# A change to a kernel

A Trainium2 kernel in raw Bass for eight cores. Each change is traced through the code before it is run; then its result is given, and at the end why.

## The inputs

From the reference program:

~~~python
D_MODEL = 1024
BATCH = 1
SEQ = 512
DEPTH = 1
MLA_HEADS = 8
MLA_NOPE = 64
MLA_ROPE = 32
MLA_V = 64
MLA_Q_RANK = 384
MLA_KV_RANK = 256
RET_HEADS = 4
RET_DK = 64
RET_DV = 128
RET_CHUNK = 128
FF_DIM = 2816
Q_BLOCK = 128
ROPE_BASE = 10000.0
NORM_EPS = 1e-6
GN_EPS = 1e-6
IN_SIZES = (MLA_Q_RANK, MLA_KV_RANK, MLA_ROPE,
            RET_HEADS * RET_DK, RET_HEADS * RET_DK, RET_HEADS * RET_DV, RET_HEADS * RET_DV,
            D_MODEL, D_MODEL)
IN_WIDTH = sum(IN_SIZES)
kernel_name = "hybrid_mla_retention_gated_macaron"
_drawn_inputs = setup_inputs
def setup_inputs(seed: int = 0) -> dict:
    key = jax.random.key(seed)
    ks = jax.random.split(key, 24)
    f32 = jnp.float32
    def w(k, shape, fan_in):
        return jax.random.normal(k, (DEPTH,) + shape, f32) * (fan_in ** -0.5)
    def gain(k, n):
        return 1.0 + 0.02 * jax.random.normal(k, (DEPTH, n), f32)
    return {
        "x": jax.random.normal(ks[0], (BATCH, SEQ, D_MODEL), f32),
        "positions": jnp.broadcast_to(jnp.arange(SEQ, dtype=jnp.int32), (BATCH, SEQ)),
        "ffn1_pre_w": gain(ks[1], D_MODEL),
        "ffn1_w1": w(ks[2], (D_MODEL, 2 * FF_DIM), D_MODEL),
        "ffn1_w2": w(ks[3], (FF_DIM, D_MODEL), FF_DIM),
        "ffn1_post_w": gain(ks[4], D_MODEL),
        "mix_pre_w": gain(ks[5], D_MODEL),
        "w_in": w(ks[6], (D_MODEL, IN_WIDTH), D_MODEL),
        "mla_q_norm_w": gain(ks[7], MLA_Q_RANK),
        "mla_w_uq": w(ks[8], (MLA_Q_RANK, MLA_HEADS * (MLA_NOPE + MLA_ROPE)), MLA_Q_RANK),
        "mla_kv_norm_w": gain(ks[9], MLA_KV_RANK),
        "mla_w_ukv": w(ks[10], (MLA_KV_RANK, MLA_HEADS * (MLA_NOPE + MLA_V)), MLA_KV_RANK),
        "ret_gn_w": gain(ks[11], RET_HEADS * RET_DV),
        "w_branch_mla": w(ks[12], (MLA_HEADS * MLA_V, D_MODEL), MLA_HEADS * MLA_V),
        "w_branch_ret": w(ks[13], (RET_HEADS * RET_DV, D_MODEL), RET_HEADS * RET_DV),
        "w_out": w(ks[14], (D_MODEL, D_MODEL), D_MODEL),
        "mix_post_w": gain(ks[15], D_MODEL),
        "ffn2_pre_w": gain(ks[16], D_MODEL),
        "ffn2_w1": w(ks[17], (D_MODEL, 2 * FF_DIM), D_MODEL),
        "ffn2_w2": w(ks[18], (FF_DIM, D_MODEL), FF_DIM),
        "ffn2_post_w": gain(ks[19], D_MODEL),
    }
def setup_inputs(seed=0):
    import zlib
    import numpy as np
    out = dict(_drawn_inputs(seed))
    spreads = {}
    factors = {'ffn1_post_w': 3.93,
     'mla_q_norm_w': 8.0,
     'mla_kv_norm_w': 8.0,
     'ret_gn_w': 32.568,
     'mix_post_w': 11.041,
     'ffn2_pre_w': 19.289,
     'ffn2_post_w': 34.744}
    for name, (base, spread) in spreads.items():
        noise = np.random.default_rng([zlib.crc32(name.encode()), seed]).standard_normal(out[name].shape)
        drawn = base * np.exp(spread * noise) if base else spread * noise
        out[name] = __import__('jax').numpy.asarray(drawn.astype(out[name].dtype))
    for name, factor in factors.items():
        out[name] = (out[name] * factor).astype(out[name].dtype)
    return out
~~~

## The kernel

This version passes the check below. Parts that the changes do not touch are left out, as marked.

~~~python
import math
import concourse.bass as bass
from concourse import mybir
F32 = mybir.dt.float32
F32R = mybir.dt.float32r
I32 = mybir.dt.int32
ACT = mybir.ActivationFunctionType
ALU = mybir.AluOpType
AX = mybir.AxisListType
CORES = 8
P = 128
D = 1024
KD = D // P
T = 512
TB = T // P
OWN = T // CORES
# ... lines 17 to 20 left out
QR, KVR = 384, 256
# ... lines 22 to 24 left out
RH, RDK, RDV = 4, 64, 128
# ... lines 26 to 28 left out
HALF = D // 2
HP = HEADS // 2
# ... lines 31 to 35 left out
RING = 4
HALVES = [slice(0, T // 2), slice(T // 2, T)]
KV_UNITS = ["ckv0", "ckv1", "kr", "rk0", "rk1", "rv0", "rv1", "rv2", "rv3", "kn", "v"]
UF1 = 0
UM = UF1 + W1_UNITS + W2_UNITS
U_END = UM + len(KV_UNITS)
UNIT_OF = {name: UM + i for i, name in enumerate(KV_UNITS)}
# ... lines 43 to 49 left out
LEFT = {"p1": "a11", "p2": "a12", "p3": "s4", "p4": "a22", "p5": "s1", "p6": "s2", "p7": "s3"}
# ... lines 51 to 55 left out
SUM_AT_STEP = {name: (e, i) for e, names in SUMS.items() for i, name in enumerate(names)}
WSLOTS, STAGES = 12, 4
LEAD_SUM, LEAD_HI, LEAD_LO = 11, 9, 8
KH = KD // 2
BLOCK = KH * P
# ... lines 61 to 67 stand in the diff
             for k0 in range(0, rows, step)]
_name, _k0, _rows, _width = OWN_UNITS.pop()
OWN_UNITS += [(_name, _k0 + r, 1, _width) for r in range(_rows)]
OWN_UNIT0 = {name: [u[0] for u in OWN_UNITS].index(name) for name, _, _, _ in OWN_PRODUCTS}
OWN_SIZE = 2048
RQ = RH * RDK
CQ0 = (QR + RQ) // 2
# ... lines 75 to 81 stand in the diff
TURN_OF = [SLOT_OF[:n + 1].count(SLOT_OF[n]) for n in range(len(OWN_UNITS))]
PRE1, POST1, PREM, CKV = 0, 1, 3, 5
# ... lines 84 to 90 left out
for _name, _n in (("pre1", KD), ("post1", KD), ("prem", KD), ("qn", NQ), ("kvn", NKV), ("gn", RH),
                  ("pre2", KD), ("eps", 1), ("eps4", 1), ("freq_m", 1), ("sign_m", 1),
                  ("freq_r", 1), ("sign_r", 1), ("half_pi", 1)):
    COLS[_name] = _at
# ... lines 95 to 103 stand in the diff
            ("bm1", 5, 0), ("mT0", 6, 1), ("h1T", 0, 1), ("mT1", 4, 1), ("wo0", 2, 1), ("wo1", 3, 1), ("ssm", 6, 1), ("h2T0", 7, 1), ("h2T1", 1, 1),
# ... lines 105 to 109 left out
READ = {name: sum(r for _, b, r in PRODUCTS[:i + 1] if b == bank) for i, (name, bank, _) in enumerate(PRODUCTS)}
READERS = {name: r for name, _, r in PRODUCTS}
# ... lines 112 to 122 left out
        step = 2.0 ** (-9 - 12 * i)
# ... lines 124 to 127 left out
def build(nc, x, pos, wf1, wfast, wkv, wown, cols, consts, rows, mask, decay, out):
    top = [-(-nc.sbuf_base // 128) * 128]
    def at(name, shape, dt, offset):
        return nc.alloc_sbuf_tensor_at(name, shape, dt, offset=offset)
# ... lines 132 to 135 left out
    raw_at = top[0]
# ... lines 137 to 146 left out
    xh = place("xh", [P, KD, T], F32R)
    xl = place("xl", [P, KD, T], F32R)
    fo = at("fo", [P, KD, T], F32, xh_at)
    sq = [place(f"sq{s}", [P, T], F32) for s in range(2)]
# ... lines 151 to 157 left out
    ones, ident, pair = cst[:, 0:P], cst[:, P:2 * P], cst[:, 2 * P:3 * P]
    gain = place("gain", [P, NCOLS], F32)
    rms = place("rms", [P, TB], F32)
    rcol = place("rcol", [P, TB], F32)
    rscol = place("rscol", [P, TB], F32)
    unread = place("unread", [P, 1], F32)
    (rown, rhalf, qss, qrms, qrec, cqfac, mrms, mrec, hrms, hrec, fss, frms, frec) = [
        place(n, [P, 1], F32) for n in ("rown rhalf qss qrms qrec cqfac mrms mrec hrms hrec fss frms frec").split()]
# ... lines 166 to 185 left out
    hres = at("hres", [P, KD, T], F32, u + 90112)
# ... lines 187 to 193 left out
    wring = [at(f"wring{i}", [P, OWN_SIZE], F32, a) for i, a in enumerate(slot_at)]
    hown = at("hown", [P, HP, 2, OWN], F32, u + 65536)
    ho = at("ho", [P, KD, OWN], F32, u + 67584)
    angle_abs = at("angle_abs", [P, 2, T], F32, u + 69632)
# ... lines 198 to 205 stand in the diff
    rkT = at("rkT", [P, 2, T], F32, u + 81920)
    cos_r = at("cos_r", [P, T], F32, u + 86016)
    sin_r = at("sin_r", [P, T], F32, u + 88064)
    kr = at("kr", [P, T], F32, u + 104448)
# ... lines 210 to 216 left out
    sm = at("sm", [P, HP, T], F32, u + 98304)
    pT = [at(f"pT{i}", [P, 2, TB, P], F32, a) for i, a in enumerate((u + 81920, u + 94208))]
# ... lines 219 to 226 stand in the diff
    oT = at("oT", [P, HP, OWN], F32, raw_at + 7168)
    mg = at("mg", [P, HALF], F32, raw_at + 8192)
# ... lines 229 to 234 left out
    h2T = at("h2T", [P, HP, 2, OWN], F32, xh_at + 26624)
    mp = at("mp", [P, HALF], F32, xh_at + 28672)
# ... lines 237 to 243 stand in the diff
        return gain[:, COLS[name]:COLS[name] + n]
    sems = ("blank_ready first0 first1 first2 first3 first_hi first_lo raw0 raw1 raw2 raw3 cols_landed cst_landed hi_ready "
            "lo_ready unit_used x0 x1 x2 x3 x4 x5 x6 x7 xh_ready xl_ready sq_ready acc_ready col_ready "
            "rms_ready rc_ready dg_ready bc_ready rsb_ready rscol_ready gs_ready silu_ready sgr_ready a_ready "
            "ah_ready al_ready f_copied fs_ready h_ready pos_landed preloaded half_done chain act_chain "
# ... lines 249 to 255 stand in the diff
    sems += [f"bank{b}_read" for b in range(8)] + [f"own{i}" for i in range(SLOTS + len(INPUT_SLOTS))]
    S = {n: nc.alloc_semaphore(n) for n in sems}
    def s3(e, lhs_hi, lhs_lo, rhs_hi, rhs_lo, dst, start, stop):
        e.matmul(dst, lhs_hi, rhs_hi, start=start, stop=False, skip_group_check=True)
        e.matmul(dst, lhs_hi, rhs_lo, start=False, stop=False, skip_group_check=True)
        return e.matmul(dst, lhs_lo, rhs_hi, start=False, stop=stop, skip_group_check=True)
    def bank_free(e, name):
        before = READ[name] - READERS[name]
        if before:
            e.wait_ge(S[f"bank{BANK[name]}_read"], before)
    def made(e, name):
        e.wait_ge(S["made"], MADE[name])
    def frees(ins, name):
        ins.then_inc(S[f"bank{BANK[name]}_read"], 1)
    def was_read(e, name):
        e.wait_ge(S[f"bank{BANK[name]}_read"], READ[name])
    def of(name, rows=slice(0, P), cols=slice(0, T)):
        return psum[rows, BANK[name], cols]
    A, B = slice(0, OWN), slice(OWN, P)
# ... lines 275 to 308 left out
        half, i = {"a21": (0, 0), "a22": (0, 1), "a11": (1, 0), "a12": (1, 1)}[kind]
# ... lines 310 to 316 left out
        dst = wsum[i % WSLOTS][:]
        for half in {"p5": (0,), "p6": (1,), "p7": (0, 1), "p3": (1,)}[p]:
# ... lines 319 to 343 left out
        src = wsum[i % WSLOTS][:] if (p, j) in SUM_AT_STEP else block_of(LEFT[p], j)[0]
# ... lines 345 to 371 left out
        src = normal_half(name) if name[0] == "b" else xcf[name][:]
# ... lines 373 to 377 left out
        src = normal_half(name) if name[0] == "b" else xcf[name][:]
        e.tensor_tensor(xcl[name][:], src, xch[name][:].bitcast(F32), ALU.subtract).then_inc(S["xcl_ready"], 1)
    def region(p, j):
        bank, half = {"p1": (6 + j % 2, 0), "p2": (6 + j % 2, 0), "p6": (j % 2, 1), "p7": (j % 2, 1),
                      "p3": (j % 2, 0), "p4": (2, 0), "p5": (5, 0)}[p]
# ... lines 383 to 388 left out
    def split_hi(e, n0):
        if n0 >= U_END:
            return
        e.wait_ge(S[f"raw{n0 % RING}"], 16 * (n0 // RING + 1))
        if n0 >= RING:
            e.wait_ge(S["unit_used"], n0 - RING + 1)
        if W1_UNITS <= n0 < W1_UNITS + RING:
            e.wait_ge(S["combo_used"], last_step((9, 8, 8, 11)[n0 - W1_UNITS]) + 1)
        e.activation(whi[n0 % RING][:], raw[n0 % RING][:], ACT.Copy).then_inc(S["hi_ready"], 1)
    def split_lo(e, n0):
        if n0 >= U_END:
            return
        e.wait_ge(S["hi_ready"], n0 + 1)
        if W1_UNITS <= n0 < W1_UNITS + RING:
            e.wait_ge(S["combo_used"], last_step((10, 7, 11, 10)[n0 - W1_UNITS]) + 1)
            e.wait_ge(S["combo_lo"], len(STEPS))
        e.tensor_tensor(wlo[n0 % RING][:], raw[n0 % RING][:], whi[n0 % RING][:].bitcast(F32),
                        ALU.subtract).then_inc(S["lo_ready"], 1)
    def tile(n0, k):
        return whi[n0 % RING][:, P * k:P * k + P], wlo[n0 % RING][:, P * k:P * k + P]
# ... lines 409 to 415 left out
    def square(e, n, i, src, cols=slice(0, T)):
        slots = 4 if n in BY_HALVES else 2
        if i >= slots:
            e.wait_ge(S["acc_ready"], AC0[n] + i - slots + 1)
        elif n:
            e.wait_ge(S["col_ready"], n - 1 if n == PREM + 1 else n)
        if i == 2 and n == PREM:
            e.wait_ge(S["al_ready"], NJ)
        e.activation(square_at(n, i)[:, cols], src, ACT.Square).then_inc(S["sq_ready"], 1)
# ... lines 425 to 429 left out
        src = square_at(n, i)[:, t]
# ... lines 431 to 437 left out
    def sum_columns(e, n):
        if n:
            e.wait_ge(S["rms_ready"], n)
        last_sq = square_at(n, CHUNKS[n] - 1)
        sources = [acc, last_sq] if n in AS_IT_IS else [acc]
        e.wait_ge(S["acc_ready"], AC0[n + 1])
        for b in blocks_of(n):
            for i, src in enumerate(sources):
                if src is last_sq and b == blocks_of(n)[0]:
                    e.wait_ge(S["sq_ready"], SQ0[n + 1])
                mm = e.matmul(psum[:, COL, b:b + 1], src[:, P * b:P * b + P], ones[:, 0:1],
                              start=i == 0, stop=i == len(sources) - 1)
        mm.then_inc(S["col_ready"], 1)
    def root(e, n, width, halve=False):
        e.wait_ge(S["col_ready"], n + 1)
        if n:
            e.wait_ge(S["rc_ready"], n)
        c = slice(blocks_of(n)[0], blocks_of(n)[-1] + 1)
        e.activation(rms[:, c], psum[:, COL, c], ACT.Sqrt, bias=g("eps4" if halve else "eps"),
                     scale=(4.0 if halve else 1.0) / width).then_inc(S["rms_ready"], 1)
    def invert(e, n):
        e.wait_ge(S["rms_ready"], n + 1)
        if n:
            e.wait_ge(S["dg_ready"], n)
        c = slice(blocks_of(n)[0], blocks_of(n)[-1] + 1)
        e.reciprocal(rcol[:, c], rms[:, c]).then_inc(S["rc_ready"], 1)
        e.wait_ge(S["rc_ready"], n + 1)
        if n:
            e.wait_ge(S["bc_ready"], n)
        shape = [P, c.stop - c.start, P]
        e.tensor_tensor(dg[:, c, :], ident[:, None, :].broadcast_to(shape), rcol[:, c, None].broadcast_to(shape),
                        ALU.mult).then_inc(S["dg_ready"], 1)
    def broadcast(e, n):
        e.wait_ge(S["dg_ready"], n + 1)
        if n == PREM:
            e.wait_ge(S["fs_ready"], KD)
        elif n in (POST1, PREM + 1, CKV):
            e.wait_ge(S["rsb_ready"], {POST1: 1, PREM + 1: 2, CKV: 3}[n])
        b = SECOND if n == POST1 + 1 else BC
        t = tokens_of(n)
        e.matmul(psum[:, b, t], ones, dg[:].rearrange("p b t -> p (b t)")[:, t], start=True,
                 stop=True).then_inc(S["bc_ready"], 1)
# ... lines 480 to 485 left out
    def keep_rs(e, n):
        e.wait_ge(S["bc_ready"], n + 1)
        if n == PREM:
            e.wait_ge(S["al_ready"], NJ)
        t = tokens_of(n)
        e.activation(rsb[:, t], psum[:, BC, t], ACT.Copy).then_inc(S["rsb_ready"], 1)
    PRE = ("pre1", "prem")
    def entered(s, half, k):
        return k + 1 if s == 0 else KD + KD * half + k + 1
    def enter_act(e, s, k, half=0):
        t = HALVES[half] if s else slice(0, T)
        if s == 0:
            if k == 0:
                e.wait_ge(S["cols_landed"], 16)
            e.wait_ge(S[f"x{k}"], 16)
        else:
            e.wait_ge(S["h_ready"], KD * half + k + 1)
        e.activation((xh if s else xh0)[:, k, t], hres[:, k, t], ACT.Copy, scale=g(PRE[s], k)).then_inc(S["xh_ready"], 1)
        if s and half:
            square(e, PREM + 1, k, hres[:, k, t], t)
    def enter_dve(e, s, k, half=0):
        t = HALVES[half] if s else slice(0, T)
        e.wait_ge(S["xh_ready"], entered(s, half, k))
        e.scalar_tensor_tensor(out=(xl if s else xl0)[:, k, t], in0=hres[:, k, t], scalar=g(PRE[s], k),
                               in1=(xh if s else xh0)[:, k, t].bitcast(F32), op0=ALU.mult, op1=ALU.subtract).then_inc(S["xl_ready"], 1)
    def last_out(e, half):
        t = HALVES[half]
        src = psum[:, 5 - half, t]
        square(e, POST1 + half, KD - 1 if half == 0 else 0, src, t)
        e.activation(fo[:, KD - 1, t], src, ACT.Copy, scale=g("post1", KD - 1)).then_inc(S["f_copied"], 1)
# ... lines 516 to 522 stand in the diff
    with block as block:
        @block.sync
        def _(sp):
            load_piece(sp, 0)
            sp.dma_start(gain[:], cols).then_inc(S["cols_landed"], 16)
# ... lines 528 to 553 left out
            def own(n):
# ... lines 555 to 565 left out
                elif slot == LATENT_SLOT:
                    sp.wait_ge(S["cnl_ready"], NKV)
                    sp.wait_ge(S["rqT_ready"], 2)
                elif slot in RING_SLOTS[::2]:
                    made(sp, "v3")
                else:
# ... lines 572 to 588 stand in the diff
            for i in range(2):
                part = slice(QUARTER * i, QUARTER * (i + 1))
                sp.wait_ge(S["fin_ready"], i + 1)
                sp.dma_start(out[:, part], fin[:, part]).then_inc(S["out_landed"], 16)
            sp.wait_ge(S["out_landed"], 2 * 16)
        @block.tensor
        def _(pe):
            def first_units():
                for k in range(KD):
                    pe.wait_ge(S["lo_ready" if k % 2 else "first_lo"], k // 2 + 1)
                    pe.wait_ge(S["xl_ready"], entered(0, 0, k))
                    for c, dst in enumerate((0, 2, 1, 3)):
                        w = slice(P * c, P * c + P)
                        mm = s3(pe, piece(whi, k)[:, w], piece(wlo, k)[:, w], xh0[:, k, :], xl0[:, k, :],
# ... lines 603 to 629 stand in the diff
                for k in ks:
                    hi, lo = tile(n0, k)
                    mm = s3(pe, hi, lo, (xh if n0 >= UM else xh0)[:, k, :], (xl if n0 >= UM else xl0)[:, k, :],
                            dst, k == 0, k == KD - 1)
                if ks[-1] == KD - 1:
                    mm.then_inc(S["unit_used"], 1)
# ... lines 636 to 697 left out
            for half in range(2):
                t = HALVES[half]
                pe.wait_ge(S["sq_ready"], SQ0[POST1] + KD - 2 + half)
                for j, (n, k, last) in enumerate(tiles_of):
                    if k == 0:
                        pe.wait_ge(S["lo_ready"], n + 1)
                    hi, lo = tile(n, k)
# ... lines 705 to 713 left out
            def project(name, ks=range(KD)):
# ... lines 715 to 733 stand in the diff
                for b in range(TB):
                    if i == 0:
                        bank_free(pe, f"rvb{b}")
                    for kk in range(2):
                        k = 2 * i + kk
                        blk = slice(P * b, P * b + P)
                        w = slice(T * kk, T * kk + T)
# ... lines 741 to 780 stand in the diff
            for rows in (A, B):
                mm = pe.matmul(of("cqT", rows, slice(2 * P, 2 * P + OWN)), cqs[rows, RQ:CQ0], ident[rows, rows],
# ... lines 783 to 795 stand in the diff
                bank_free(pe, f"rs{i}")
# ... lines 797 to 959 left out
        def _(act):
# ... lines 961 to 1069 left out
            for m in range(2, KD - 1):
# ... lines 1071 to 1073 left out
                act.wait_ge(S["unit_used"], u0 + 3)
                f_out(m)
                split_hi(act, u0 + 6)
            preload(act, ACT.Sqrt)
# ... lines 1078 to 1105 stand in the diff
            act.wait_ge(S["rope_args"], 1)
            act.activation(cos_r[:], angle_abs[:, 1, :], ACT.Sin, bias=g("half_pi"), scale=-1.0).then_inc(S["sin_ready"], 1)
            act.activation(sin_r[:], angle[:, 1, :], ACT.Sin, scale=g("sign_r")).then_inc(S["sin_ready"], 1)
            act.wait_ge(S["ho_ready"], 2)
            act.activation(rope_m[64:96, :], angle_abs[64:96, 0, :], ACT.Sin, bias=g("half_pi", rows=slice(64, 96)),
                           scale=-1.0).then_inc(S["sin_ready"], 1)
            act.activation(rope_m[96:P, :], angle[96:P, 0, :], ACT.Sin,
                           scale=g("sign_m", rows=slice(96, P))).then_inc(S["sin_ready"], 1)
            for c in range(NKV):
                was_read(act, f"ckv{c}")
# ... lines 1116 to 1134 stand in the diff
            frees(ins, "cqrq")
            split_hi(act, UNIT_OF["kn"])
# ... lines 1137 to 1154 stand in the diff
            for i in range(HP):
# ... lines 1156 to 1158 left out
            was_read(act, "y")
# ... lines 1160 to 1166 stand in the diff
                frees(act.activation(vtok[:, b, :], of(f"v{b}"), ACT.Copy), f"v{b}")
            scale = 1.0 / math.sqrt(DQK)
# ... lines 1169 to 1228 left out
        def _(dve):
# ... lines 1230 to 1373 left out
            for half in range(2):
                t = HALVES[half]
                for k in range(KD + 2):
                    if k < KD:
                        if k == 0:
                            dve.wait_ge(S["bc_ready"], POST1 + half + 1)
                        dve.tensor_tensor(fo[:, k, t], fo[:, k, t], psum[:, (BC, SECOND)[half], t],
                                          ALU.mult).then_inc(S["fs_ready"], 1)
                    if k >= 2:
                        enter_dve(dve, 1, k - 2, half)
                    if k < KD:
                        if half == 0 and k == 0:
# ... lines 1386 to 1401 stand in the diff
            dve.wait_ge(S["ho_ready"], 2)
# ... lines 1403 to 1411 left out
            link(dve.tensor_tensor(av[0][64:96, :], of("kr", slice(96, P)), rope_m[96:P, :], ALU.mult))
            frees(dve.tensor_tensor(av[1][64:96, :], of("kr", slice(64, 96)), rope_m[64:96, :], ALU.mult), "kr")
# ... lines 1414 to 1416 left out
            def rotate(i):
                name = f"rk{i}"
                used(name)
                dve.wait_ge(S["cos_scaled"], 2)
                if i:
                    dve.wait_ge(S["rk_ready"], i)
                else:
                    dve.wait_ge(S["kr_ready"], 1)
                for q in range(4):
                    src, dst = slice(32 * (q ^ 1), 32 * (q ^ 1) + 32), slice(32 * q, 32 * q + 32)
                    ins = dve.tensor_tensor(av[0][dst, :], of(name, src), sin_r[src, :], ALU.mult)
                link(ins)
                frees(dve.tensor_tensor(av[1][:], of(name), cos_r[:], ALU.mult), name)
# ... lines 1430 to 1440 stand in the diff
            for c in range(NKV):
# ... lines 1442 to 1453 left out
            for q in range(4):
                src, dst = slice(32 * (q ^ 1), 32 * (q ^ 1) + 32), slice(32 * q, 32 * q + 32)
                ins = dve.tensor_tensor(part[dst], rq[src], sin_r[src, None, 0:OWN].broadcast_to([32, 2, OWN]), ALU.mult)
            link(ins)
            frees(dve.tensor_tensor(turned, rq, cos_r[:, None, 0:OWN].broadcast_to([P, 2, OWN]), ALU.mult), "cqT")
            was_read(dve, "cqT")
# ... lines 1460 to 1465 stand in the diff
                made(dve, f"rs{i}")
# ... lines 1467 to 1473 left out
            for i, src in enumerate((slice(96, P), slice(64, 96))):
                ins = dve.tensor_tensor(by_head[i], of("qT", src).rearrange("p (h t) -> p h t", h=HEADS),
# ... lines 1476 to 1489 left out
                                           in1=heads_of, op0=ALU.mult, op1=ALU.add), "y")
# ... lines 1491 to 1497 stand in the diff
            for b in range(2, TB):
# ... lines 1499 to 1505 left out
            scale = 1.0 / math.sqrt(DQK)
# ... lines 1507 to 1536 left out
                dve.tensor_tensor(mg[:, part], tm[:, part], tr[:, part], ALU.add).then_inc(S["merged"], 1)
# ... lines 1538 to 1586 left out
        def _(pool):
# ... lines 1588 to 1605 left out
            weight_sum(pool, *SUMS["pool"][2])
# ... lines 1607 to 1624 stand in the diff
            made(pool, "uq")
# ... lines 1626 to 1643 left out
        for part, (k0, n) in enumerate(zip(PART0, PART)):
# ... lines 1645 to 1655 left out
    w_in, uq, ukv = w["w_in"][0], w["mla_w_uq"][0], w["mla_w_ukv"][0]
    at = np.cumsum([0, QR, KVR, ROPE, RH * RDK, RH * RDK, RH * RDV, RH * RDV, D, D])
    half = ROPE // 2
# ... lines 1659 to 1674 left out
    own = {
        "cqrq": w_in[:, np.r_[at[0]:at[0] + CQ0, at[3]:at[4], at[0] + CQ0:at[1]]], "rg": w_in[:, at[6]:at[7]],
        "uq": uq[:, np.concatenate([DQK * h + head for h in range(HEADS)])],
        "gm": w_in[:, at[7]:at[8]], "gr": w_in[:, at[8]:at[9]],
        "br": w["w_branch_ret"][0], "bm": w["w_branch_mla"][0][by_pair], "wo": w["w_out"][0].reshape(KD, P, D)[BY_COLUMN].reshape(D, D),
        "w2": w2.reshape(2, NJ // 2, P, D).transpose(1, 0, 2, 3).reshape(FF, D),
    }
    for i, (c0, width) in enumerate(zip(W1_COL0, W1_COLS)):
# ... lines 1683 to 1685 left out
    for n, (name, k0, rows_in, width) in enumerate(OWN_UNITS):
        own_units[n, :, :rows_in * width] = tiles(own[name][P * k0:P * (k0 + rows_in)], [np.arange(width)])[0]
    cols = np.zeros((P, NCOLS), np.float32)
# ... lines 1689 to 1700 left out
    rows = np.stack([np.repeat(w[key][0].reshape(2, HALF), OWN, axis=0) for key in ("mix_post_w", "ffn2_post_w")], axis=1)
# ... lines 1702 to 1705 left out
    for core in range(CORES):
# ... lines 1707 to 1725 left out
~~~

## The check

Each version is built for the chip and then run in the instruction-level simulator with its race detector on. The run must end, and the outputs must be finite and agree with the reference within bounds. A version can fail by a data race, a semaphore race, a deadlock, NaN or inf, wrong values, a read of memory that it has not written, or a refusal by the build. The simulator fills memory that was never written with NaN and refuses most reads of bytes that still belong to an earlier tile.

## Change 1, to the kernel above

~~~diff
--- before.py
+++ after.py
@@ -61,7 +61,7 @@
 TH = T // 2
 W1_COLS = [512, 512, 384]
 W1_COL0 = [0, 512, 1024]
-OWN_PRODUCTS = ([("cqrq", KD, QR + RH * RDK, 2), ("rg", KD, RH * RDV, 4), ("gm", KD, D, 2), ("gr", KD, D, 2),
+OWN_PRODUCTS = ([("rg", KD, RH * RDV, 4), ("cqrq", KD, QR + RH * RDK, 2), ("gm", KD, D, 2), ("gr", KD, D, 2),
                  ("uq", NQ, HEADS * P, 2), ("br", 4, D, 2), ("bm", 4, D, 2), ("wo", KD, D, 2)]
                 + [(f"w1_{i}", KD, 4 * w, 1) for i, w in enumerate(W1_COLS)] + [("w2", NJ, D, 2)])
 OWN_UNITS = [(name, k0, min(step, rows - k0), width) for name, rows, width, step in OWN_PRODUCTS
@@ -75,7 +75,8 @@
 EARLY_SLOTS, SLOTS = 8, 15
 RING_SLOTS, LATENT_SLOT, KEY_SLOTS, INPUT_SLOTS = (8, 9, 10, 11), 12, (13, 14), (15, 16)
 EARLY_UNITS = [u[0] for u in OWN_UNITS].index("br")
-SLOT_ORDER = [12, 6, 7, 0, 1, 9, 11, 2, 3, 4, 5, 8, 10, 13, 14]
+GATES = [u[0] for u in OWN_UNITS].index("uq")
+SLOT_ORDER = [6, 7, 0, 1, 2, 3, 4, 5, 12, 9, 11, 8, 10, 13, 14]
 SLOT_OF = [INPUT_SLOTS[n - OWN_UNIT0["uq"]] if u[0] == "uq" else
            n % EARLY_SLOTS if n < EARLY_UNITS else SLOT_ORDER[(n - EARLY_UNITS) % SLOTS]
            for n, u in enumerate(OWN_UNITS)]
@@ -95,9 +96,9 @@
     _at += _n
 NCOLS = _at
 BY_UNIT = ["ckv0", "ckv1", "kr", "rk0", "rk1", "rvb0", "rvb1", "rvb2", "rvb3"]
-PRODUCTS = [("ckv0", 0, 1), ("ckv1", 1, 1), ("kr", 2, 1), ("rk0", 3, 1), ("rown", 5, 1), ("rk1", 4, 1), ("cqrq", 5, 1),
-            ("rg", 6, 1), ("cqss", 2, 1), ("rvb0", 0, 1), ("rvb1", 1, 1), ("rvb2", 2, 1), ("rvb3", 3, 1), ("cqT", 5, 1), ("gm", 4, 1),
-            ("gr", 6, 1), ("uq", 7, 1), ("rs0", 6, 1), ("rs1", 4, 1), ("qT", 5, 2), ("kn0", 0, 2), ("kn1", 1, 2),
+PRODUCTS = [("ckv0", 0, 1), ("ckv1", 1, 1), ("kr", 2, 1), ("rg", 3, 1), ("cqrq", 5, 1), ("rk0", 3, 1), ("rown", 7, 1),
+            ("gm", 6, 1), ("rk1", 4, 1), ("cqss", 2, 1), ("rvb0", 0, 1), ("rvb1", 1, 1), ("rvb2", 2, 1), ("rvb3", 3, 1),
+            ("cqT", 5, 1), ("gr", 4, 1), ("uq", 7, 1), ("rs0", 6, 1), ("rs1", 4, 1), ("qT", 5, 2), ("kn0", 0, 2), ("kn1", 1, 2),
             ("kn2", 2, 2), ("kn3", 3, 2), ("y", 2, 1), ("v0", 6, 1), ("v1", 7, 1), ("v2", 0, 1), ("v3", 1, 1),
             ("yT", 7, 1), ("s0", 5, 1), ("s1", 4, 1), ("s2", 2, 1), ("s3", 3, 1), ("br", 1, 1),
             ("pT0", 5, 1), ("pT1", 4, 1), ("pT2", 2, 1), ("o0", 6, 2), ("pT3", 3, 1), ("o1", 7, 2), ("bm0", 0, 0),
@@ -198,8 +199,8 @@
     h1tok = at("h1tok", [P, HALF], F32, u + 69632)
     cqs = at("cqs", [P, QR], F32, u + 71680)
     cqn = at("cqn", [P, NQ, OWN], F32, u + 73216)
-    qtok = at("qtok", [P, T], F32, u + 73984)
-    qf = at("qf", [P, HP, 2, OWN], F32, u + 76032)
+    tm = at("tm", [P, HALF], F32, u + 73984)
+    tr = at("tr", [P, HALF], F32, u + 76032)
     rq_pair = at("rq_pair", [P, 2, 2, OWN], F32, acc_at)
     sg = at("sg", [P, 2, RDV], F32, u + 78592)
     maskb = at("maskb", [P, T], F32, u + 79616)
@@ -219,8 +220,8 @@
     dec = at("dec", [P, RH, TB, OWN], F32, u + 106496)
     postm_row = at("postm_row", [P, HALF], F32, u + 110592)
     post2_row = at("post2_row", [P, HALF], F32, dg_at)
-    tm = at("tm", [P, HALF], F32, raw_at)
-    tr = at("tr", [P, HALF], F32, raw_at + 2048)
+    qtok = at("qtok", [P, T], F32, raw_at)
+    qf = at("qf", [P, HP, 2, OWN], F32, raw_at + 2048)
     yc = at("yc", [P, 2, RDV], F32, raw_at + 4096)
     yg = at("yg", [P, 2, RDV], F32, raw_at + 5120)
     yT = at("yT", [P, 2, 2, OWN], F32, raw_at + 6144)
@@ -237,7 +238,7 @@
     fin = at("fin", [P, HALF], F32, xh_at + 30720)
     assert u + 112768 <= nc.sbuf_usable_end, (u, nc.sbuf_usable_end)
     psum = nc.alloc_psum_tensor("psum", [P, 8, T], F32)
-    COL, BC, SECOND = 6, 7, 3
+    COL, BC, SECOND = 6, 7, 4
     def g(name, i=0, rows=slice(0, P)):
         return gain[rows, COLS[name] + i:COLS[name] + i + 1]
     def gains(name, n):
@@ -249,7 +250,7 @@
             "rope_args sin_ready cos_scaled cn_scaled cnh_ready cnl_ready kr_ready kr_spread rk_ready "
             "ho_ready made own_used mask_landed dec_landed postm_landed post2_landed out_landed cq_square "
             "cq_factor cqn_ready rqT_ready q_rope max_ready exp_ready inv_ready prob_ready y_root "
-            "yg_ready merged m_square h2_ready h2_square h2_factor f_square fin_ready xn_ready t_ready "
+            "yg_ready merged m_square h2_ready sg_ready h2_square h2_factor f_square fin_ready xn_ready t_ready "
             "xch_ready xcl_ready pool_sum dve_sum combo_hi combo_lo combo_used seed_p6 seed_p3 seed_p4 gate1_ready "
             "gate2_ready p5_kept sum_ready low_ready high_ready x_again").split()
     sems += [f"stage{i}{h}_landed" for i in range(STAGES) for h in range(2)]
@@ -516,7 +517,7 @@
     F_BANK = [4, 5, 0, 5, 4, 5, 4]
     def W1_BANK(j, up):
         return 4 + up if j == 2 else j % 2 + 2 * up
-    SUM_AT, CAST_AT = (1, 3), (4, 6)
+    CAST_AT = 3
     LAG = 2
     WARM_START = 28
     block = nc.Block()
@@ -572,17 +573,16 @@
                     sp.wait_ge(S["unit_used"], UNIT_OF["rv3"] + 1)
                 size = rows_in * width
                 sp.dma_start(wring[slot][:, 0:size], wown[n][:, 0:size]).then_inc(S[f"own{slot}"], 16)
-            before = {UM + RING: 4, UM + RING + 3: EARLY_SLOTS - 4}
-            early = iter(range(EARLY_SLOTS))
+            early = iter(range(GATES))
             for n in range(UM + RING, U_END):
-                for _ in range(before.get(n, 0)):
+                for _ in range({UM + RING: 4, UM + RING + 1: 2, UM + RING + 3: GATES - 6}.get(n, 0)):
                     own(next(early))
                 load(sp, wkv[n - UM], n)
             sp.dma_start(maskb[:], mask).then_inc(S["mask_landed"], 16)
             sp.wait_ge(S["sin_ready"], 4)
             sp.dma_start(dec[:], decay).then_inc(S["dec_landed"], 16)
             sp.dma_start(postm_row[:], rows[:, 0, :]).then_inc(S["postm_landed"], 16)
-            for n in range(EARLY_SLOTS, len(OWN_UNITS)):
+            for n in [*range(EARLY_UNITS, EARLY_UNITS + 4), *range(GATES, EARLY_UNITS), *range(EARLY_UNITS + 4, len(OWN_UNITS))]:
                 own(n)
                 if n == EARLY_UNITS:
                     sp.dma_start(post2_row[:], rows[:, 1, :]).then_inc(S["post2_landed"], 16)
@@ -603,27 +603,26 @@
                                 psum[:, dst, :], k == 0, k == KD - 1)
                     if k % 2:
                         mm.then_inc(S["unit_used"], 1)
-            def mixer_units(n0, banks):
-                for half in range(2):
-                    t = HALVES[half]
-                    lags = [LAG if half == 0 and c == 2 else 0 for c in range(len(banks))]
-                    for step in range(KD + max(lags)):
-                        if step < KD:
-                            pe.wait_ge(S["xl_ready"], entered(1, half, step))
-                        for c, dst in enumerate(banks):
-                            k = step - lags[c]
-                            if not 0 <= k < KD:
-                                continue
-                            if k == 0 and half == 0:
-                                pe.wait_ge(S["lo_ready"], n0 + c + 1)
-                            hi, lo = tile(n0 + c, k)
-                            mm = s3(pe, hi, lo, xh[:, k, t], xl[:, k, t], psum[:, dst, t], k == 0, k == KD - 1)
-                            if k == KD - 1 and half:
-                                mm.then_inc(S["unit_used"], 1)
-                        if step == SUM_AT[half]:
-                            sum_columns(pe, (POST1 + 1, PREM)[half])
-                        if step == CAST_AT[half]:
-                            broadcast(pe, (POST1 + 1, PREM)[half])
+            def mixer_half(half, n0, banks):
+                t = HALVES[half]
+                lags = [LAG if half == 0 and c == 2 else 0 for c in range(len(banks))]
+                for step in range(KD + max(lags)):
+                    if step < KD:
+                        pe.wait_ge(S["xl_ready"], entered(1, half, step))
+                    for c, dst in enumerate(banks):
+                        k = step - lags[c]
+                        if not 0 <= k < KD:
+                            continue
+                        if k == 0 and half == 0:
+                            pe.wait_ge(S["lo_ready"], n0 + c + 1)
+                        hi, lo = tile(n0 + c, k)
+                        mm = s3(pe, hi, lo, xh[:, k, t], xl[:, k, t], psum[:, dst, t], k == 0, k == KD - 1)
+                        if k == KD - 1 and half:
+                            mm.then_inc(S["unit_used"], 1)
+                    if half == 0 and step == 6:
+                        sum_columns(pe, POST1 + 1)
+                    if half and step == CAST_AT:
+                        broadcast(pe, PREM)
             def unit8(n0, dst, ks=range(KD)):
                 if ks[0] == 0:
                     pe.wait_ge(S["lo_ready"], n0 + 1)
@@ -715,19 +714,37 @@
                 if ks[0] == 0:
                     bank_free(pe, name)
                 unit8(UNIT_OF[name], of(name), ks)
-            mixer_units(UM, (0, 1, 2))
-            pe.wait_ge(S["fs_ready"], 2 * KD)
-            project("rk0", range(2))
-            sum_columns(pe, PREM + 1)
-            project("rk0", range(2, 5))
-            broadcast(pe, PREM + 1)
-            project("rk0", range(5, KD))
-            pe.wait_ge(S["f_copied"], KD + 1)
-            pe.wait_ge(S["rscol_ready"], 1)
-            pe.matmul(of("rown", cols=slice(0, 1)), pair[0:OWN, :], rscol[0:OWN, 0:1], start=True,
-                      stop=True).then_inc(S["made"], 1)
-            project("rk1")
-            sum_columns(pe, CKV)
+            def own_rows(name):
+                for n in range(OWN_UNIT0[name], len(OWN_UNITS)):
+                    unit, k0, rows_in, width = OWN_UNITS[n]
+                    if unit != name:
+                        return
+                    pe.wait_ge(S[f"own{SLOT_OF[n]}"], 16 * TURN_OF[n])
+                    for r in range(rows_in):
+                        yield k0 + r, wring[SLOT_OF[n]], r * width, r == rows_in - 1
+            def own_product(name, lhs, widths, between=None):
+                bank_free(pe, name)
+                total = OWN_PRODUCTS[[p[0] for p in OWN_PRODUCTS].index(name)][1]
+                for k, w, col, last in own_rows(name):
+                    for rows_out, c0, width in ((A, 0, widths[0]), (B, widths[0], widths[1])):
+                        mm = pe.matmul(of(name, rows_out, slice(0, width)), lhs(k), w[:, col + c0:col + c0 + width],
+                                       start=k == 0, stop=k == total - 1, skip_group_check=True)
+                    if last and k < total - 1:
+                        mm.then_inc(S["own_used"], 1)
+                        if between:
+                            between()
+                            between = None
+                mm.then_inc(S["made"], 1)
+            def turn(name, src, n):
+                for c in range(n):
+                    mm = pe.transpose(of(name, cols=slice(P * c, P * c + P)), src(c), ident)
+                return mm
+            def pair_sum(name, parts, ready, count):
+                bank_free(pe, name)
+                pe.wait_ge(S[ready], count)
+                for i, col in enumerate(parts):
+                    mm = pe.matmul(of(name, cols=slice(0, 1)), pair, col, start=i == 0, stop=i == len(parts) - 1)
+                mm.then_inc(S["made"], 1)
             def ret_values(i):
                 n0 = UNIT_OF[f"rv{i}"]
                 pe.wait_ge(S["lo_ready"], n0 + 1)
@@ -741,40 +758,30 @@
                         mm = s3(pe, xh[:, k, blk], xl[:, k, blk], whi[n0 % RING][:, w], wlo[n0 % RING][:, w],
                                 of(f"rvb{b}"), k == 0, k == KD - 1)
                 mm.then_inc(S["unit_used"], 1)
-            def own_rows(name):
-                for n in range(OWN_UNIT0[name], len(OWN_UNITS)):
-                    unit, k0, rows_in, width = OWN_UNITS[n]
-                    if unit != name:
-                        return
-                    pe.wait_ge(S[f"own{SLOT_OF[n]}"], 16 * TURN_OF[n])
-                    for r in range(rows_in):
-                        yield k0 + r, wring[SLOT_OF[n]], r * width, r == rows_in - 1
-            def own_product(name, lhs, widths):
-                bank_free(pe, name)
-                total = OWN_PRODUCTS[[p[0] for p in OWN_PRODUCTS].index(name)][1]
-                for k, w, col, last in own_rows(name):
-                    for rows_out, c0, width in ((A, 0, widths[0]), (B, widths[0], widths[1])):
-                        mm = pe.matmul(of(name, rows_out, slice(0, width)), lhs(k), w[:, col + c0:col + c0 + width],
-                                       start=k == 0, stop=k == total - 1, skip_group_check=True)
-                    if last and k < total - 1:
-                        mm.then_inc(S["own_used"], 1)
-                mm.then_inc(S["made"], 1)
-            def turn(name, src, n):
-                for c in range(n):
-                    mm = pe.transpose(of(name, cols=slice(P * c, P * c + P)), src(c), ident)
-                return mm
-            def pair_sum(name, parts, ready, count):
-                bank_free(pe, name)
-                pe.wait_ge(S[ready], count)
-                for i, col in enumerate(parts):
-                    mm = pe.matmul(of(name, cols=slice(0, 1)), pair, col, start=i == 0, stop=i == len(parts) - 1)
-                mm.then_inc(S["made"], 1)
-            pe.wait_ge(S["ho_ready"], 2)
+            mixer_half(0, UM, (0, 1, 2))
+            pe.wait_ge(S["ho_ready"], 1)
+            pe.wait_ge(S["f_copied"], KD + 1)
+            own_product("rg", lambda k: ho[:, k, :], (2 * RDV, 2 * RDV), lambda: broadcast(pe, POST1 + 1))
             own_product("cqrq", lambda k: ho[:, k, :], (CQ0, CQ0))
-            pe.wait_ge(S["rms_ready"], CKV + 1)
-            own_product("rg", lambda k: ho[:, k, :], (2 * RDV, 2 * RDV))
+            sum_columns(pe, PREM)
+            mixer_half(1, UM, (0, 1, 2))
+            sum_columns(pe, PREM + 1)
+            project("rk0", range(3))
+            broadcast(pe, PREM + 1)
+            project("rk0", range(3, KD))
+            pe.wait_ge(S["rscol_ready"], 1)
+            pe.wait_ge(S["rsb_ready"], 3)
+            pe.matmul(of("rown", cols=slice(0, 1)), pair[0:OWN, :], rscol[0:OWN, 0:1], start=True,
+                      stop=True).then_inc(S["made"], 1)
+            pe.wait_ge(S["rms_ready"], PREM + 2)
+            own_product("gm", lambda k: ho[:, k, :], (HALF, HALF))
+            pe.wait_ge(S["fs_ready"], 2 * KD)
+            project("rk1")
+            was_read(pe, "gm")
+            sum_columns(pe, CKV)
             pair_sum("cqss", [qss[:]], "cq_square", 2)
             ret_values(0)
+            was_read(pe, "rown")
             broadcast(pe, CKV)
             was_read(pe, "cqrq")
             turn("cqT", lambda c: cqs[:, P * c:P * c + P], 2)
@@ -783,13 +790,13 @@
                                start=True, stop=True, skip_group_check=True)
             mm.then_inc(S["made"], 1)
             ret_values(1)
-            own_product("gm", lambda k: ho[:, k, :], (HALF, HALF))
+            own_product("gr", lambda k: ho[:, k, :], (HALF, HALF))
             ret_values(2)
             ret_values(3)
-            own_product("gr", lambda k: ho[:, k, :], (HALF, HALF))
             pe.wait_ge(S["cqn_ready"], 1)
             pe.wait_ge(S["cn_scaled"], NKV)
             own_product("uq", lambda k: cqn[:, k, :], (T, T))
+            pe.wait_ge(S["rms_ready"], CKV + 1)
             pe.wait_ge(S["rqT_ready"], 2)
             pe.wait_ge(S["rk_ready"], 2)
             for i in range(2):
@@ -1078,28 +1085,27 @@
             act.wait_ge(S["half_done"], 1)
             last_out(act, 0)
             root(act, POST1, D, halve=True)
-            for half in range(2):
-                for k in range(KD):
-                    enter_act(act, 1, k, half)
-                    if half:
-                        if k == SUM_AT[1] + 2:
-                            root(act, PREM, D)
-                        if k == KD - 1:
-                            keep_rs(act, PREM)
-                        continue
-                    if k in (0, 1):
-                        split_hi(act, UM + 1 + k)
-                    if k == 3:
-                        act.wait_ge(S["unit_used"], UM)
-                        last_out(act, 1)
-                    if k == 7:
-                        split_hi(act, UM + 3)
-                    if k == 4:
-                        root(act, POST1 + 1, D, halve=True)
-                    for i in {4: (0, 1), 5: (2, 3), 6: (4, 5), 7: (6, 7)}.get(k, ()):
-                        square(act, PREM, i, hres[:, i, HALVES[0]], HALVES[0])
+            for k in range(KD):
+                enter_act(act, 1, k, 0)
+                if k in (0, 1):
+                    split_hi(act, UM + 1 + k)
+                if k == 3:
+                    act.wait_ge(S["unit_used"], UM)
+                    last_out(act, 1)
+            split_hi(act, UM + 3)
+            root(act, POST1 + 1, D, halve=True)
+            for i in range(KD):
+                square(act, PREM, i, hres[:, i, HALVES[0]], HALVES[0])
+            for k in range(KD):
+                enter_act(act, 1, k, 1)
+                if k == 2:
+                    made(act, "rg")
+                    frees(act.activation(sg[:].rearrange("p j d -> p (j d)"), of("rg", cols=slice(0, 2 * RDV)), ACT.Copy), "rg")
+                if k == 5:
+                    root(act, PREM, D)
+            keep_rs(act, PREM)
+            root(act, PREM + 1, D)
             split_hi(act, UNIT_OF["rk1"])
-            root(act, PREM + 1, D)
             keep_rs(act, PREM + 1)
             split_hi(act, UNIT_OF["rv0"])
             split_hi(act, UNIT_OF["rv1"])
@@ -1116,19 +1122,23 @@
                 square(act, CKV, c, cf[:, c, :])
             split_hi(act, UNIT_OF["rv2"])
             made(act, "rown")
-            act.activation(rhalf[:], of("rown", cols=slice(0, 1)), ACT.Copy, scale=0.5)
+            act.activation(rhalf[:], of("rown", cols=slice(0, 1)), ACT.Copy, scale=0.5).then_inc(S["act_chain"], 1)
             frees(act.activation(rown[:], of("rown", cols=slice(0, 1)), ACT.Copy), "rown")
-            split_hi(act, UNIT_OF["rv3"])
-            root(act, CKV, KVR)
             made(act, "cqrq")
             was_read(act, "rown")
             latents = ((A, slice(0, CQ0)), (B, slice(RQ, CQ0)))
             for rows, c in latents:
-                act.activation(sq[1][rows, c], of("cqrq", rows, c), ACT.Square, scale=rown[rows, :],
+                act.activation(tm[rows, c], of("cqrq", rows, c), ACT.Square, scale=rown[rows, :],
                                accum_out=qss[rows, :]).then_inc(S["cq_square"], 1)
             act.activation(cqs[B, 0:RQ], of("cqrq", B, slice(0, RQ)), ACT.Copy)
+            made(act, "gm")
+            act.wait_ge(S["act_chain"], 1)
+            act.wait_ge(S["cq_square"], 2)
+            frees(act.activation(tm[:], of("gm"), ACT.Tanh, scale=rhalf[:]), "gm")
+            root(act, CKV, KVR)
             made(act, "cqss")
             frees(act.activation(qrms[:], of("cqss", cols=slice(0, 1)), ACT.Sqrt, bias=g("eps"), scale=1.0 / QR), "cqss")
+            split_hi(act, UNIT_OF["rv3"])
             act.wait_ge(S["cq_factor"], 1)
             for rows, c in latents:
                 ins = act.activation(cqs[rows, c], of("cqrq", rows, c), ACT.Copy, scale=cqfac[rows, :])
@@ -1137,18 +1147,14 @@
             for c in range(NKV):
                 act.wait_ge(S["cn_scaled"], c + 1)
                 act.activation(cnh[:, c, :], cf[:, c, :], ACT.Copy, scale=g("kvn", c)).then_inc(S["cnh_ready"], 1)
-            made(act, "rg")
-            frees(act.activation(sg[:].rearrange("p j d -> p (j d)"), of("rg", cols=slice(0, 2 * RDV)), ACT.Silu,
-                                 scale=rown[:]), "rg")
             split_hi(act, UNIT_OF["v"])
-            made(act, "gm")
-            act.wait_ge(S["lo_ready"], U_END)
-            frees(act.activation(tm[:], of("gm"), ACT.Tanh, scale=rhalf[:]), "gm")
+            was_read(act, "rg")
+            act.activation(sg[:], sg[:], ACT.Silu, scale=rown[:]).then_inc(S["sg_ready"], 1)
+            made(act, "gr")
+            frees(act.activation(tr[:], of("gr"), ACT.Tanh, scale=rhalf[:]), "gr")
             act.wait_ge(S["unit_used"], UNIT_OF["rv3"] + 1)
             for b in range(TB):
                 frees(act.activation(rv[:, b, :], of(f"rvb{b}"), ACT.Copy, scale=rscol[:, b:b + 1]), f"rvb{b}")
-            made(act, "gr")
-            frees(act.activation(tr[:], of("gr"), ACT.Tanh, scale=rhalf[:]), "gr")
             made(act, "qT")
             frees(act.activation(qf[0:NOPE, :, :, :].rearrange("p c h t -> p (c h t)"), of("qT", slice(0, NOPE)),
                                  ACT.Copy), "qT")
@@ -1160,7 +1166,7 @@
             for j in range(2):
                 act.activation(sq[0][:, RDV * j:RDV * j + RDV], yc[:, j, :], ACT.Square,
                                accum_out=yss[:, j:j + 1]).then_inc(S["act_chain"], 1)
-            act.wait_ge(S["act_chain"], 2)
+            act.wait_ge(S["act_chain"], 3)
             act.activation(yrms[:], yss[:], ACT.Sqrt, bias=g("eps"), scale=1.0 / RDV).then_inc(S["y_root"], 1)
             for b in range(2):
                 made(act, f"v{b}")
@@ -1386,16 +1392,19 @@
                             dve.wait_ge(S["x_again"], 16)
                         dve.wait_ge(S["fs_ready"], KD * half + k + 1)
                         dve.tensor_tensor(hres[:, k, t], hres[:, k, t], fo[:, k, t], ALU.add).then_inc(S["h_ready"], 1)
-                    if half == 0 and k == 4:
+                    if half == 0 and k in (2, 3):
+                        split_lo(dve, UM + k - 1)
+                    if half == 0 and k == 6:
                         accumulate(dve, POST1 + 1, 0)
-                    if half and k == CAST_AT[1] + 1:
+                    if half and k == 7:
                         invert(dve, PREM)
-                    if half == 0 and k == 5:
-                        invert(dve, POST1 + 1)
+                if half == 0:
+                    invert(dve, POST1 + 1)
+                    split_lo(dve, UM + 3)
             invert(dve, PREM + 1)
+            dve.tensor_copy(rscol[:], rcol[:]).then_inc(S["rscol_ready"], 1)
             dve.scalar_tensor_tensor(out=angle_abs[:], in0=angle[:], scalar=-1.0, in1=angle[:], op0=ALU.mult,
                                      op1=ALU.max).then_inc(S["rope_args"], 1)
-            dve.tensor_copy(rscol[:], rcol[:]).then_inc(S["rscol_ready"], 1)
             def used(name):
                 dve.wait_ge(S["unit_used"], UNIT_OF[name] + 1)
             dve.wait_ge(S["rsb_ready"], 3)
@@ -1430,11 +1439,11 @@
                 was_read(dve, name)
                 dve.tensor_tensor(rkT[:, i, :], av[1][:], av[0][:], ALU.add).then_inc(S["rk_ready"], 1)
             rotate(0)
-            rotate(1)
-            invert(dve, CKV)
             was_read(dve, "cqss")
             link(dve.reciprocal(qrec[:], qrms[:]))
             dve.tensor_tensor(cqfac[:], qrec[:], rown[:], ALU.mult).then_inc(S["cq_factor"], 1)
+            invert(dve, CKV)
+            rotate(1)
             for c in range(NKV):
                 dve.wait_ge(S["bc_ready"], CKV + 1)
                 dve.tensor_tensor(cf[:, c, :], cf[:, c, :], psum[:, BC, :], ALU.mult).then_inc(S["cn_scaled"], 1)
@@ -1460,6 +1469,7 @@
             for hh, r in enumerate((A, B)):
                 dve.tensor_tensor(rq_pair[r, :, hh, :], turned[r], part[r], ALU.add).then_inc(S["rqT_ready"], 1)
             made(dve, "uq")
+            dve.wait_ge(S["lo_ready"], U_END)
             frees(dve.tensor_copy(qtok[:], of("uq")), "uq")
             dve.wait_ge(S["dec_landed"], 16)
             for i in range(2):
@@ -1491,7 +1501,7 @@
             dve.wait_ge(S["y_root"], 1)
             link(dve.reciprocal(yrec[:], yrms[:]))
             was_read(dve, "y")
-            was_read(dve, "rg")
+            dve.wait_ge(S["sg_ready"], 1)
             for j in range(2):
                 dve.scalar_tensor_tensor(out=yg[:, j, :], in0=yc[:, j, :], scalar=yrec[:, j:j + 1], in1=sg[:, j, :],
                                          op0=ALU.mult, op1=ALU.mult).then_inc(S["yg_ready"], 1)
@@ -1607,18 +1617,14 @@
             scaled(5)
             for name in SUMS["pool"][3:]:
                 weight_sum(pool, *name)
-            split_lo(pool, UM + 1)
-            split_lo(pool, UM + 2)
+            pool.wait_ge(S["h_ready"], KD)
+            pool.wait_ge(S["unit_used"], UM)
+            pool.tensor_tensor(ho[:], hres[:, :, 0:OWN], gains("prem", KD)[:, :, None].broadcast_to([P, KD, OWN]),
+                               ALU.mult).then_inc(S["ho_ready"], 1)
             for k in range(2 * KD):
                 accumulate(pool, PREM + k // KD, k % KD)
-                if k == KD - 1:
-                    pool.wait_ge(S["lo_ready"], UM + 3)
-                    split_lo(pool, UM + 3)
-            pool.wait_ge(S["h_ready"], 2 * KD)
             pool.tensor_copy(hown[:].rearrange("p c h t -> p h c t"),
                              hres[:, :, 0:OWN].rearrange("p (h c) t -> p h c t", h=2)).then_inc(S["ho_ready"], 1)
-            pool.tensor_tensor(ho[:], hres[:, :, 0:OWN], gains("prem", KD)[:, :, None].broadcast_to([P, KD, OWN]),
-                               ALU.mult).then_inc(S["ho_ready"], 1)
             for n in range(UM + 4, U_END):
                 split_lo(pool, n)
             pool.wait_ge(S["lo_ready"], U_END)
~~~

### Trace

1. The diff in order.
- `OWN_PRODUCTS`: rg moves ahead of cqrq.
- `GATES` is new, and `SLOT_ORDER` is permuted.
- `PRODUCTS`: rg goes to bank 3, rown to 7, gm to 6, gr to 4, in a new order.
- tm/tr and qtok/qf exchange addresses.
- `SECOND` goes from bank 3 to bank 4; `sg_ready` is new; `SUM_AT` goes and `CAST_AT` becomes 3.
- SP: 14 early units, and a new order of the later units.
- PE: `mixer_half`, with rg and cqrq between the halves; gm, rk1 and gr move; new `was_read` waits.
- ACT: squares, roots, the raw rg copy, a later Silu, Tanh of gm and gr.
- DVE: `split_lo` of UM+1..UM+3, moved inverts and rotate, a `lo_ready` wait before qtok.
- Pool: ho is made earlier, and its `split_lo` calls of UM+1..UM+3 and two waits go.

2. Units. rg has 8 rows in steps of 4: units 0, 1. cqrq has units 2..5, gm 6..9, gr 10..13, so `GATES` = 14. uq has 3 rows in steps of 2: units 14, 15. `EARLY_UNITS` = 16. Slots by `n % 8`: rg 0,1; cqrq 2..5; gm 6,7,0,1; gr 2..5. Units 16, 17, 18, 19 then take slots 6, 7, 0, 1, the slots of gm; 20..23 take the slots of gr; unit 24 takes slot 12. An rg unit holds 4*512 = 2048 elements, which equals `OWN_SIZE`.

3. SP early loads. Units 0..3 go before UM+4, 4 and 5 before UM+5, 6..13 before UM+7. Can this deadlock? Units 8 and 9 need rg consumed, 10..13 need cqrq. Both products use only units 0..5 and half-0 data, so PE reaches them without rv2, the load behind them. No cycle shows. The reuse wait inside `own` and the early waits of slots 4 and 5 are left out.

4. `lo_ready` by two engines. DVE splits UM+1 at k=2, UM+2 at k=3 and UM+3 after half 0. Could Pool count UM+4 before UM+3? Pool first finishes `accumulate` for PREM+1, whose squares need `h_ready` above KD, and those increments come from DVE ops after `split_lo(dve, UM + 3)` on a strict FIFO. The order holds. ACT's `split_hi(UM+1)` follows `enter_act` k=0, which needs only DVE k=0, so DVE does not block itself. Who splits UM is left out.

5. PE before the second half. `sum_columns(POST1+1)` at step 6 waits for xl of k=6, made at DVE k=8, after `accumulate` at k=6. `invert(POST1+1)` follows the half, and the broadcast waits for `dg_ready` 3 inside rg. That broadcast writes bank 4, last read by `last_out(1)`; `pe.wait_ge(S["f_copied"], KD + 1)` covers it. rg in bank 3 and cqrq in bank 5 are first products there, and bank 5's `last_out(0)` is under the same wait.

6. Bank 3: rk0 waits for `bank3_read` 1, the rg copy on ACT at half 1, k=2. That copy needs only `made` rg. Bank 4: rk1 follows `fs_ready` 2*KD, after the last reads of SECOND. gr waits for rk1's read and rs1 for gr's.

7. Bank 6: gm follows `rms_ready` PREM+2 = 5, the root of PREM+1. `was_read(pe, "gm")` stands before `sum_columns(CKV)`, and `rms_ready` CKV+1 = 6 stands before rs0. Bank 7: rown follows `rsb_ready` 3, `broadcast(CKV)` follows `was_read(pe, "rown")`, and uq follows `cn_scaled`. These banks close.

8. `made` order on PE: rg, cqrq, rown, gm, cqss, cqT, gr, uq. This matches the new `PRODUCTS` order.

9. ho. It reads tokens 0..63 of hres, half 0, after `h_ready` KD, and takes `ho_ready` 1. hown takes 2, and ACT and DVE wait for 2 before rope_m. PE waits for 1. The bytes under ho are guarded by `unit_used` UM.

10. ACT scratch. Squares now land in tm, and Tanh overwrites it after `cq_square` 2. rhalf is read after `act_chain` 1, and the y chain count becomes 3 (1+2). Silu reads sg in place after `was_read(act, "rg")`, and yg waits for `sg_ready`. The address of `angle` is left out, so its overlap with tm cannot be formed.

11. qtok at `raw_at`. DVE now waits for `lo_ready` U_END. ACT's split of v needs `unit_used` UM+7, met by rv1 on PE, which precedes uq. No cycle. The same DVE wait precedes qf through rs and qT.

12. The later SP loop: `for n in [*range(EARLY_UNITS, EARLY_UNITS + 4), *range(GATES, EARLY_UNITS), ...]`. Its first trip is n=16. The unchanged line `if n == EARLY_UNITS:` then starts `post2_row` into `at("post2_row", ..., dg_at)`, 2048 bytes per partition. The name says these are the bytes of `dg` ([P, 4, 128] F32, also 2048); its place line is left out. What held this DMA back before? Unit 16 had slot 12, `LATENT_SLOT`, and SP waited for `cnl_ready` NKV and `rqT_ready` 2. `cnl_ready` comes after `cn_scaled`, hence after `bc_ready` CKV+1, when dg has had its last read.

13. What holds it back now? Unit 16 is in slot 6, whose earlier tenant is unit 6, the first gm unit. A reuse wait on that tenant is met during gm on PE. Other waits ahead on SP: the load of v needs its raw slot freed by rv1 (about `lo_ready` UM+7); `split_hi(rv1)` needs `unit_used` UM+3, met by the mixer. `sin_ready` 4 is incremented by ACT before the CKV squares. None of them follows CKV.

14. The uses of dg still to come: PE runs gm, rk1, `sum_columns(CKV)`, `ret_values(0)`, then `broadcast(pe, CKV)`, which reads dg. DVE's `invert(dve, CKV)` writes dg after `root(act, CKV)`, and that root stands after Tanh of gm, so after `made` gm. The DMA can be in flight from the first gm unit on. Could the second half of `own` still order it? Its printed branches give slot 12, the even ring slots (`made` v3) and an else of `unit_used` rv3+1. If unit 16 fell into that else, the wait would follow PE's `broadcast(CKV)`; but slot 6 has a live gm tenant, so its branch must be a reuse wait, which is left out. A wait on its tenant puts nothing after CKV.

15. Effect: DMA write against DVE write and PE read of the same SBUF bytes, with no semaphore between them. The Trainium skill's DMA page says the ordering available is the completion semaphore; `post2_landed` is not waited for by `invert(CKV)` in its printed body. If the DMA lands first, dg also destroys post2_row, so values would be wrong too, but the detector meets the unordered pair first.

16. Weighing. The bank moves, the raw rg copy and the qtok exchange each have a closing wait. The post2_row load lost the latent-slot wait because unit 16 changed slots and moved to the front, while dg still serves CKV. The forecast is a data race on dg/post2_row; the remaining doubt is the unseen reuse wait in `own`.

Verdict before the run: it fails with a data race (chance of passing: 15 in 100).

### Result

The version failed with a data race.

~~~text
RaceCondition: Single-core race (core 0)
WRITE(dg_71) without proper synchronization with prior op WRITE(post2_row_220) that updates post2_landed to 16, but this WRITE only waited on post2_landed >= 0. The prior op is SDMA packets on HWDGE queue of SP (qSPDynamicHW) engines 0,1,2,3,4,5,6,7,8,9,10,11,12,13,14,15 (#113 on engine 0).
Prior Instruction I-428 :  SP DMACopy out=[dt.float32@post2_row_220_set:[[512, 128], [1, 512]]] in=[dt.float32@rows_set+512:[[1024, 128], [1, 512]]] queue=qSPDynamicHW mode=Copy oob_is_err=True cce_op=AluOpType.bypass single_packet=False ant_dge_precooked=True  update:S[post2_landed]+=16
Current Instruction I-6356 : DVE TensorTensor wait:S[bc_ready]>=5 out=[dt.float32@dg_71_set:[[512, 128], [1, 512]]] in=[dt.float32@cst_72_set+128:[[384, 128], [0, 4], [1, 128]], dt.float32@rcol_75_set:[[4, 128], [1, 4], [0, 128]]] op=AluOpType.mult  update:S[dg_ready]++1
~~~

## Trying a fix

Steps 12 to 15 found it: I-428 is the `post2_row` load behind unit 16, I-6356 is `invert(dve, CKV)`, whose `bc_ready` 5 precedes the last broadcast. Tying the load to the unit in `LATENT_SLOT`, now 24, restores the lost `cnl_ready` and `rqT_ready` waits.

~~~diff
--- before.py
+++ after.py
@@ -585,5 +585,5 @@
             for n in [*range(EARLY_UNITS, EARLY_UNITS + 4), *range(GATES, EARLY_UNITS), *range(EARLY_UNITS + 4, len(OWN_UNITS))]:
                 own(n)
-                if n == EARLY_UNITS:
+                if n == EARLY_UNITS + SLOT_ORDER.index(LATENT_SLOT):
                     sp.dma_start(post2_row[:], rows[:, 1, :]).then_inc(S["post2_landed"], 16)
             for i in range(2):
~~~

`SLOT_ORDER.index(LATENT_SLOT)` is 8, so the load follows unit 24, whose `own` waits for `cnl_ready` NKV and thus for the last read of dg. No wait is added, and units 14 to 23 precede it as before, so no new deadlock shows. post2_row is needed only near the end. The remaining risk is a second fault after `invert(CKV)`, in the moved tm, tr, qtok and qf or in left-out reuse waits. Chance of passing: 77 in 100.

The patched version passed the check.

The run confirms that the load placed after unit 24 no longer races with `dg`; the patched version was not run on a chip. It cures the fault, using the waits in the `LATENT_SLOT` branch, and keeps the new slots and unit order. The load is now issued behind units 17 to 24 and the two uq units, 14 and 15, instead of right behind unit 16. That unit 24 reaches that branch, and that `post2_row` is needed only near the end, rests partly on left-out lines.

## Why change 1 failed

The deciding rule comes from the code and the message: a DMA that writes bytes which other engines still use under another name must be ordered against those uses by semaphore waits. Before the change, unit 16's old slot 12 held the load back. A chip would be exposed too (not run): the Trainium skill's DMA page leaves only semaphores to order a DMA, so `dg` could overwrite the loaded gains, or the DMA could overwrite `dg` before PE reads it.

The trace in hindsight. The forecast was right, and steps 12 to 14 decided it. Recounted and holding: `GATES` 14, `EARLY_UNITS` 16, unit 24 in slot 12, `lo_ready` UM+7 before the load of v, `act_chain` 3 and `bc_ready` 6. Step 12 took the overlap from the name `dg_at`; the message settles it. Step 14 rested on the left-out reuse wait in `own`; the message shows that it does not order the pair. Step 10's doubt about `angle` under tm and step 9's guard of ho's bytes rested on left-out lines; the patched version, with the same lines, raised no failure there in the simulator.

To carry over. When weight units are reordered or given new slots, check every DMA tied to a unit's index: the wait that protected its destination may have belonged to the old slot, so compare it with the last use of the tensor sharing those bytes.
